# A change to a kernel

A Trainium2 kernel in raw Bass. Each change is traced through the code before it is run; then its result is given, and at the end why.

## The inputs

From the reference program:

~~~python
D_MODEL = 1024
BATCH = 1
SEQ = 256
DEPTH = 2
CHUNK = 64
Q_BLOCK = 128
HEAD_DIM = 64
RMS_EPS = 1e-6
A_HEADS = 4
A_V_DIM = 2 * HEAD_DIM
B_HEADS = 8
IDX_HEADS = 4
IDX_DIM = HEAD_DIM
TOPK_MAX = 256
C_HEADS = D_MODEL // HEAD_DIM
C_LEFT_CHUNKS = 8
C_BAND = (C_LEFT_CHUNKS + 1) * CHUNK
C_REL_CLIP = 128
T5_BUCKETS = 32
T5_MAX_DIST = 1024
T5_HEADS = A_HEADS + B_HEADS
N_GROUPS = 4
EXPERTS_PER_GROUP = 8
N_EXPERTS = N_GROUPS * EXPERTS_PER_GROUP
EXPERT_TOPK = 2
D_EXPERT = D_MODEL // 2
N_EVEN = (DEPTH + 1) // 2
N_ODD = DEPTH // 2
AB_WIDTHS = (A_HEADS * 2 * HEAD_DIM, A_HEADS * 2 * HEAD_DIM, A_HEADS * A_V_DIM,
             B_HEADS * HEAD_DIM, HEAD_DIM, HEAD_DIM, IDX_HEADS * IDX_DIM, IDX_DIM, IDX_HEADS)
AB_SPLITS = tuple(sum(AB_WIDTHS[:i + 1]) for i in range(len(AB_WIDTHS) - 1))
AB_IN = sum(AB_WIDTHS)
AB_OUT = A_HEADS * A_V_DIM + B_HEADS * HEAD_DIM
NEG = -1e30
kernel_name = "hybrid_chunk_causal_diff_dsa_band_hmoe"
def setup_inputs(seed: int = 0) -> dict:
    key = jax.random.key(seed)
    ks = jax.random.split(key, 20)
    f32 = jnp.float32
    def nrm(k, shape, fan_in):
        return jax.random.normal(k, shape, f32) * (fan_in ** -0.5)
    def gain(k, shape):
        return 1.0 + 0.02 * jax.random.normal(k, shape, f32)
    return {
        "x": jax.random.normal(ks[0], (BATCH, SEQ, D_MODEL), f32),
        "t5_bias": 0.2 * jax.random.normal(ks[1], (T5_BUCKETS, T5_HEADS), f32),
        "ln_mix": gain(ks[2], (DEPTH, D_MODEL)),
        "ln_ffn": gain(ks[3], (DEPTH, D_MODEL)),
        "ln_final": gain(ks[4], (D_MODEL,)),
        "ab_w_in": nrm(ks[5], (N_EVEN, D_MODEL, AB_IN), D_MODEL),
        "ab_w_out": nrm(ks[6], (N_EVEN, AB_OUT, D_MODEL), AB_OUT),
        "diff_lambda": 0.1 * jax.random.normal(ks[7], (N_EVEN, 4, HEAD_DIM), f32),
        "diff_subln": gain(ks[8], (N_EVEN, A_V_DIM)),
        "c_w_in": nrm(ks[9], (N_ODD, D_MODEL, 3 * C_HEADS * HEAD_DIM), D_MODEL),
        "c_w_out": nrm(ks[10], (N_ODD, C_HEADS * HEAD_DIM, D_MODEL), C_HEADS * HEAD_DIM),
        "c_rel_bias": 0.2 * jax.random.normal(ks[11], (N_ODD, 2 * C_REL_CLIP + 1, C_HEADS), f32),
        "moe_w_rg": nrm(ks[12], (DEPTH, D_MODEL, N_GROUPS), D_MODEL),
        "moe_b_rg": 0.01 * jax.random.normal(ks[13], (DEPTH, N_GROUPS), f32),
        "moe_w_re": nrm(ks[14], (DEPTH, D_MODEL, N_EXPERTS), D_MODEL),
        "moe_b_re": 0.01 * jax.random.normal(ks[15], (DEPTH, N_EXPERTS), f32),
        "moe_w_gate": nrm(ks[16], (DEPTH, N_EXPERTS, D_MODEL, D_EXPERT), D_MODEL),
        "moe_w_up": nrm(ks[17], (DEPTH, N_EXPERTS, D_MODEL, D_EXPERT), D_MODEL),
        "moe_w_down": nrm(ks[18], (DEPTH, N_EXPERTS, D_EXPERT, D_MODEL), D_EXPERT),
    }
def setup_inputs(seed=0):
    import zlib
    import numpy as np
    out = dict(_drawn_inputs(seed))
    spreads = {}
    factors = {'ln_final': 2.867, 'moe_b_rg': 7.136, 'moe_b_re': 2.922}
    for name, (base, spread) in spreads.items():
        noise = np.random.default_rng([zlib.crc32(name.encode()), seed]).standard_normal(out[name].shape)
        drawn = base * np.exp(spread * noise) if base else spread * noise
        out[name] = __import__('jax').numpy.asarray(drawn.astype(out[name].dtype))
    for name, factor in factors.items():
        out[name] = (out[name] * factor).astype(out[name].dtype)
    return out
~~~

## The kernel

This version passes the check below. Parts that the changes do not touch are left out, as marked.

~~~python
from contextlib import ExitStack
import numpy as np
import concourse.bass as bass
from concourse import mybir
FP32 = mybir.dt.float32
INT32 = mybir.dt.int32
ALU = mybir.AluOpType
ACT = mybir.ActivationFunctionType
AX = mybir.AxisListType
P = 128
SEQ, D, DEPTH = 256, 1024, 2
NT = SEQ // P
NK = D // P
CHUNK = 64
EPS = 1e-6
A_HEADS, B_HEADS, C_HEADS, IDX_HEADS, HD = 4, 8, 16, 4, 64
# ... lines 17 to 23 left out
GROUPS, PER_GROUP, TOP_EXPERTS = 4, 8, 2
EXPERTS = GROUPS * PER_GROUP
F = D // 2
NF = F // P
ROUTES = GROUPS + EXPERTS
CW = 256
# ... lines 30 to 37 left out
AT_ONCE = 2
SLOTS = P // AT_ONCE
PAIRS = EXPERTS // AT_ONCE
MAX_PASSES = SEQ // SLOTS
# ... lines 42 to 44 left out
UP_CHUNKS = 4
KPU = NK // UP_CHUNKS
CHUNKS = 2 * UP_CHUNKS + NF
BL = SEQ + P - 1
BW = BL + 1
PICKS = NT * AT_ONCE
UNITS = 16
# ... lines 52 to 57 left out
ROUND = PLACES // (PLACES - CHUNKS)
# ... lines 59 to 88 left out
def events(layer):
# ... lines 90 to 103 left out
    return out + [("step", n, None) for n in range(step, UNITS + FLUSH)]
# ... lines 105 to 110 stand in the diff
AREA = SLOTS * (AT_ONCE + 1)
COPIES = AT_ONCE * NT
FIRST_COPIES = 1 + NK // PER_BANK * (COPIES - 1)
# ... lines 114 to 122 left out
def build(nc, x, x_turned, gain0, t5, ln_mix, ln_ffn, ln_final, ab_in, ab_out, lam, subln, c_in, c_out, rel,
          w_rg, b_rg, w_re, b_re, w_gate, w_up, w_down, consts, hot_t5, hot_rel, out):
    ctx = ExitStack()
    with ctx:
        def sb(name, shape, dt=FP32):
            return ctx.enter_context(nc.sbuf_tensor(name, shape, dt))
        def sem(name):
            return ctx.enter_context(nc.semaphore(name))
# ... lines 131 to 137 left out
        mix = sb("mix", [P, 6144])
        gain_att = sb("gain_att", [P, D + ATT * 2 * SEQ])
        wr = sb("wr", [P, NK, ROUTES])
        br_gain = sb("br_gain", [P, DEPTH * ROUTES + 2 * DEPTH * NK])
        br = br_gain[:, 0:DEPTH * ROUTES].rearrange("p (l n) -> p l n", l=DEPTH)
        drop0 = sb("drop0", [P, P])
        sm = sb("sm", [P, 128])
        more_passes = sb("more_passes", [1, 1], INT32)
        PS = ctx.enter_context(nc.psum_tensor("PS", [P, 8, 512], FP32))
        bounce = nc.dram_tensor("bounce", [DEPTH, C_HEADS, BW], FP32, kind="Internal")
        wo = places[:, CHUNKS:PLACES, :].rearrange("p c (k n) -> p c k n", n=D)
        xn = acts[:, 0:NT * D].rearrange("p (t n) -> p t n", t=NT)
        xT = acts[:, NT * D:2 * NT * D].rearrange("p (k n) -> p k n", k=NK)
        kon = acts[:, 2 * NT * D:2 * NT * D + 3 * P + SEQ]
        sorted_x = [acts[:, NT * D:2 * NT * D], acts[:, 0:NT * D]]
        gain = gain_att[:, 0:D]
        att = gain_att[:, D:].rearrange("p (u a n) -> p u a n", u=ATT, a=2)
        ident = kon[:, 0:P]
        before = kon[:, P:2 * P]
        ones = kon[:, 2 * P:3 * P]
        def at(base, *shape):
            n = int(np.prod(shape))
            ap = mix[:, base:base + n]
            if len(shape) == 2:
                ap = ap.rearrange("p (a b) -> p a b", b=shape[1])
            if len(shape) == 3:
                ap = ap.rearrange("p (a b c) -> p a b c", b=shape[1], c=shape[2])
            return ap
# ... lines 166 to 177 left out
        qkC = at(0, 16, SEQ)
        vC = at(4096, NT, D)
# ... lines 180 to 186 stand in the diff
        rank = at(4096, NT, EXPERTS)
        comb = at(4160, NT, EXPERTS)
        tables = at(4224, 3, MAX_PASSES * EXPERTS).bitcast(INT32)
        hid = at(4608, F)
        hidT = gain_att[:, SLOT_W:SLOT_W + F].rearrange("p (a b) -> p a b", a=NF)
        lg = at(4608, NT, ROUTES)
# ... lines 193 to 199 stand in the diff
        now_slots = drop0[:, 8:8 + SLOTS]
# ... lines 201 to 210 left out
        rstd = sm[:, 2:4]
        half = sm[:, 4:12]
# ... lines 213 to 220 left out
        gain_col = br_gain[:, DEPTH * ROUTES:DEPTH * ROUTES + 2 * DEPTH * NK]
        left = sm[:, 112:114]
# ... lines 223 to 228 stand in the diff
            n = once(i, c)
# ... lines 230 to 245 left out
        s_xud, s_xua, s_xs = sem("x_gained_dve"), sem("x_gained_act"), sem("x_scaled")
        s_dg, s_rb, s_rbs = sem("rstd_diagonal"), sem("rstd_rows"), sem("rstd_rows_sb")
        s_known = sem("counts_copied")
        s_wrg = sem("router_gained")
        s_hturn, s_hgain = sem("h_turned"), sem("h_gained")
        s_gain, s_ss, s_ms, s_rs, s_xn = sem("gain_in"), sem("squares"), sem("mean_sq"), sem("rstd"), sem("normed")
# ... lines 252 to 257 left out
        s_tp, s_pt, s_pv, s_out = sem("p_turned"), sem("pT_ready"), sem("pv_done"), per_layer("out_read")
# ... lines 259 to 262 left out
        s_h = sem("residual")
        s_wr, s_br = per_layer("router_in"), sem("router_bias_in")
        s_lg, s_rd, s_re, s_ch, s_rk = (sem("route_logits"), sem("route_diff"), sem("route_exp"), sem("chosen"), sem("ranked"))
        s_go = per_layer("routed")
        s_used = per_layer("chunks_used")
        s_now, s_pk, s_pw = per_layer("columns_copied"), sem("picked"), per_layer("pick_weighted")
        s_wt, s_base = sem("weights_known"), sem("bases_known")
        s_g, s_xa, s_xd = sem("gathered"), sem("gathered_act"), sem("gathered_dve")
        s_xg, s_pkt, s_pkT = per_layer("xg_ready"), per_layer("pick_turned"), per_layer("pickT_ready")
        s_si, s_hi = per_layer("silu_ready"), per_layer("hidden_ready")
        s_ht, s_hT = per_layer("hid_turned"), per_layer("hidT_ready")
# ... lines 274 to 280 stand in the diff
        block = ctx.enter_context(nc.Block())
# ... lines 282 to 287 left out
        def _(sp):
# ... lines 289 to 336 left out
            for l in range(DEPTH):
# ... lines 338 to 363 left out
                if l == 0:
                    sp.wait_ge(s_ssa, 3 * 4)
                for c in range(OUT_CHUNKS + 1, OUT_CHUNKS + 1 + IN_BIAS):
                    chunk(l, KEPT, KEPT, c)
                for m in range(OUT_CHUNKS):
                    sp.wait_ge(s_od[l], 3 + m + 1)
# ... lines 370 to 376 stand in the diff
                    chunk(l, 1, 1, c)
                for i in range(2, 2 * ROUND):
                    for c in range(0, CHUNKS, 2):
                        if once(i, c) is None:
                            sp.wait_ge(s_used[l], used_before(i, c + 1))
                            two_chunks(l, i, i, c)
                sp.wait_ge(s_go[l], 1)
                trips = sp.snap(sp.value_load(more_passes[0:1, 0:1], min_val=0, max_val=MAX_PASSES - 1) * PAIRS + PAIRS)
                with sp.Fori(0, trips // ROUND - 2) as g:
                    for i in range(2 * ROUND, 3 * ROUND):
# ... lines 387 to 393 stand in the diff
            sp.wait_ge(s_final, 16 * 2 * NT)
        @block.gpsimd
        def _(pool):
            pool.memset(half, -0.5).then_inc(s_half, 1)
# ... lines 398 to 407 left out
            for l in range(DEPTH):
# ... lines 409 to 422 left out
                pool.tensor_tensor(wr[:, :, :], wr[:, :, :], gain_col[:, (DEPTH + l) * NK:(DEPTH + l + 1) * NK].unsqueeze(2)
                                   .broadcast_to((P, NK, ROUTES)), ALU.mult).then_inc(s_wrg, 1)
                for t in range(NT):
                    rstd_of(2 * l + 1, t)
                def pick_rows(i, first=False):
# ... lines 428 to 434 stand in the diff
                    if not first:
                        pool.wait_ge(s_pkt[l], i)
# ... lines 437 to 457 left out
            for t in range(NT):
                pool.wait_ge(s_ss, 2 * DEPTH * NT + 1 + t)
                pool.tensor_scalar(ssq_eps[:, t:t + 1], ssq[:, 2 * t:2 * t + 1], EPS, None, ALU.add).then_inc(s_ms, 1)
                pool.wait_ge(s_ms, 2 * DEPTH * NT + 2 * t + 1)
                pool.wait_ge(s_ss, 2 * DEPTH * NT + 3 + t)
                pool.tensor_tensor(ssq_eps[:, t:t + 1], ssq[:, 2 * t + 1:2 * t + 2], ssq_eps[:, t:t + 1], ALU.add).then_inc(s_ms, 1)
                pool.wait_ge(s_ms, 2 * DEPTH * NT + 2 * t + 2)
# ... lines 465 to 475 stand in the diff
                act.wait_ge(s_turn, 4 * j + 2 * t + 2)
                act.activation(xT[:, 4:8, t * P:(t + 1) * P], PS[:, 2 * t + 1].rearrange("p (k n) -> p k n", k=4), ACT.Copy)\
# ... lines 478 to 517 left out
            def mixer(l):
                for what, n, _ in events(l):
# ... lines 520 to 529 left out
                    elif what == "spread":
                        spread_copy()
# ... lines 532 to 539 stand in the diff
                            exps(l, n)
# ... lines 541 to 559 left out
            act.activation(rstd_rows, PS[:, 0, 0:SEQ], ACT.Copy).then_inc(s_rbs, 1)
            act.wait_ge(s_vec, 2)
            act.activation(rows_rel, PS[0:C_HEADS, 5, 0:BW], ACT.Copy).then_inc(s_vecsb, 1)
            act.wait_ge(s_lred, 2)
# ... lines 564 to 571 stand in the diff
                        act.activation(xT[:, 2:4, t * P:(t + 1) * P], PS[:, 2 * t + 1, 0:2 * P].rearrange("p (k n) -> p k n", k=2),
                                       ACT.Copy).then_inc(s_ta, 1)
# ... lines 574 to 580 left out
                for t in range(NT):
                    act.wait_ge(s_h, 4 * l + 2 * t + 2)
                    squares(2 * l + 1, t, mix[:, (4 + t) * D:(5 + t) * D])
# ... lines 584 to 596 stand in the diff
                    return [entry_of(i, e, j) for j in range(3)]
                def ranges(entries, ready, blocks=slice(0, NK), first_of_all=False):
                    for e in range(AT_ONCE):
                        first, to, second = entries[e]
                        for t, start, at_col in ((0, first, e * SLOTS), (1, second, to + e * SLOTS)):
                            src = acts[:, bass.ds(start + (NT * D if t == 0 else 0), NK * SEQ)].rearrange("p (b n) -> p b n", b=NK)
                            dst = mix[:, bass.ds(at_col, NK * AREA)].rearrange("p (b n) -> p b n", b=NK)
                            if not (first_of_all and e == t == 0):
                                act.wait_ge(s_xg[l], ready + 2 * e + t)
                            act.activation(dst[:, blocks, 0:SLOTS], src[:, blocks, 0:SLOTS], ACT.Copy).then_inc(s_xg[l], 1)
                def first_ranges(to0, first1, to1, second1):
                    def dst(at_col, ks):
                        return mix[:, bass.ds(at_col, NK * AREA)].rearrange("p (b n) -> p b n", b=NK)[:, ks, 0:SLOTS]
# ... lines 610 to 612 left out
                    act.activation(xg[:, :, 0:SLOTS], sorted_x[0].rearrange("p (b n) -> p b n", b=NK)[:, :, 0:SLOTS], ACT.Copy)\
                        .then_inc(s_xg[l], 1)
                    for b in range(NK // PER_BANK):
                        ks = slice(b * PER_BANK, (b + 1) * PER_BANK)
# ... lines 617 to 649 stand in the diff
                act.wait_ge(s_base, 3 * l + 2)
                to0, first1 = entry_of(0, 0, 1), entry_of(0, 1, 0)
# ... lines 652 to 656 left out
                act.wait_ge(s_base, 3 * l + 3)
# ... lines 658 to 670 stand in the diff
                with act.Fori(0, trips - (ROUND + LAST)) as i:
                    experts(i + ROUND)
# ... lines 673 to 690 left out
        def _(dve):
            chain = [0]
            def link(ins):
                chain[0] += 1
                ins.then_inc(s_dve, 1)
# ... lines 696 to 702 stand in the diff
                dve.wait_ge(s_turn, 4 * j + 2 * t + 1)
                dve.tensor_copy(xT[:, 0:4, t * P:(t + 1) * P], PS[:, 2 * t].rearrange("p (k n) -> p k n", k=4)).then_inc(s_td, 1)
# ... lines 705 to 795 left out
            def residual(l, q):
                t, n = q // 2, q % 2
# ... lines 798 to 816 stand in the diff
                return group[:, t].unsqueeze(2).broadcast_to((P, GROUPS, PER_GROUP))
# ... lines 818 to 827 stand in the diff
                link(dve.tensor_tensor_scan(upg[:, t], group[:, t], group[:, t], 0.0, ALU.add, ALU.max))
# ... lines 829 to 843 left out
            def weights(l, t, known=None):
# ... lines 845 to 855 left out
                ins = dve.tensor_tensor(ge(comb[:, t]), by_expert(t), ee.unsqueeze(1).broadcast_to((P, GROUPS, PER_GROUP)), ALU.mult)
                if known is None:
                    link(ins)
                else:
                    ins.then_inc(known, 1)
            def picks(l, t):
                dve.wait_ge(s_rk, 2 * NT * l + 2 * t + 1)
# ... lines 863 to 876 stand in the diff
                    link(dve.tensor_scalar(tables[0:1, 1, cols], part, float(SLOTS), None, ALU.min))
                    link(dve.tensor_scalar(part, known[0:1, 0, 0:EXPERTS], -1.0, float(SLOTS * j), ALU.mult, ALU.add))
# ... lines 879 to 891 left out
            def passes(l):
                link(dve.tensor_tensor(total, known[:, 0, 0:EXPERTS], known[:, 1, 0:EXPERTS], ALU.add))
                link(dve.tensor_reduce(mxc, total, AX.X, ALU.max))
                for j in range(1, MAX_PASSES):
                    link(dve.tensor_scalar(stp[:, j:j + 1], mxc, float(SLOTS * j), None, ALU.is_gt))
                link(dve.tensor_reduce(stp[:, 0:1], stp[:, 1:MAX_PASSES], AX.X, ALU.add))
                later_entries()
                dve.tensor_copy(more_passes[:, :], stp[0:1, 0:1]).then_inc(s_go[l], 1)
# ... lines 900 to 906 stand in the diff
                dve.wait_ge(s_xt[k // 2], 16)
                dve.tensor_scalar(x_gained[:, k], x_raw[:, k], gain_col[:, k:k + 1], None, ALU.mult).then_inc(s_xud, 1)
# ... lines 909 to 929 left out
            for l in range(DEPTH):
# ... lines 931 to 946 left out
                residual(l, 0)
# ... lines 948 to 980 stand in the diff
                trips = dve.snap(more * PAIRS + PAIRS)
# ... lines 982 to 988 stand in the diff
                    dve.wait_ge(s_sca[l], n + 1)
                    dve.tensor_tensor(h[:, t, cols], PS[:, Y_BANK[q]], h[:, t, cols], ALU.add).then_inc(s_add[l], 1)
# ... lines 991 to 1001 left out
                if l + 1 < DEPTH:
# ... lines 1003 to 1009 stand in the diff
                scaled(2 * DEPTH, t, slice(512 * t, 512 * t + 512))
        @block.tensor
        def _(pe):
            mm = nc.tensor.matmul
# ... lines 1014 to 1154 left out
            def out_part(l, q, part, signal=False):
                t, b = q // 2, q % 2
                for m in part:
                    k = m if q == 3 else OUT_ORDER[l][m]
                    if q == 0:
                        pe.wait_ge(s_place[l][CHUNKS + k // KPC], 16)
                    if l:
                        src = qkC[:, k]
                    else:
                        src = qB[:, k - 4] if k >= 4 else xT[:, k]
                    last = mm(PS[:, OUT_BANK[q]], src[:, t * P:(t + 1) * P], wo[:, k // KPC, k % KPC, 512 * b:512 * b + 512],
                              start=(m == 0), stop=(m == NK - 1))
                    if q == 3 and m % KPC == KPC - 1:
                        last.then_inc(s_od[l], 1)
                    elif m == NK - 1:
                        last.then_inc(s_od[l], 1)
# ... lines 1171 to 1209 left out
            def route(l, t, ks=range(NK)):
                if t == 0:
                    pe.wait_ge(s_wrg, l + 1)
                for k in ks:
                    if k == 0:
# ... lines 1215 to 1226 stand in the diff
                mm(PS[:, 4, o:o + EXPERTS], before, chose_before[:, t, 0:EXPERTS], start=True, stop=False)
                mm(PS[:, 4, o:o + EXPERTS], ones, chose_before[:, t, EXPERTS:2 * EXPERTS], start=False, stop=True).then_inc(s_rk, 1)
                mm(PS[:, 5, o:o + 2 * EXPERTS + 1], ones, chose_before[:, t], start=True, stop=True).then_inc(s_rk, 1)
            def gather(l, t, banks=range(NK // PER_BANK)):
                pe.wait_ge(s_pk, NT * l + t + 1)
                for b in banks:
                    bank = GATHER_BANK[t][b]
                    if bank == 5:
# ... lines 1235 to 1241 stand in the diff
                    if once(n, c) is not None:
                        pe.wait_ge(s_once[once(n, c)], (AT_ONCE if once(n, c) == 0 else 1) * 16 * (l + 1))
                    else:
                        pe.wait_ge(s_place[l][signal_of(n, c)], rounds * (16 * (ROUND * CHUNKS // PLACES)) + 16 * loads(l, n, c))
                def up_chunk(i, first, n, rounds, c):
                    part = c // UP_CHUNKS
                    if first and c == 0:
                        pe.wait_ge(s_xa, NK // PER_BANK * (l + 1))
                    if first and 0 < c < NK // PER_BANK - 1:
                        gather(l, 1, [c + 1])
                    if first and c < UP_CHUNKS:
                        pe.wait_ge(s_xg[l], 3 * c + 4)
                    if not first and c == 0:
                        pe.wait_ge(s_xg[l], i * COPIES + FIRST_COPIES)
                    if not first and c == UP_CHUNKS:
                        pe.wait_ge(s_pkT[l], i)
                    chunk_there(n, c, rounds)
                    w = [slot(n, c, e).rearrange("p (k n) -> p k n", k=KPU) for e in range(AT_ONCE)]
                    for kk in range(KPU):
                        k = c % UP_CHUNKS * KPU + kk
                        for e in range(AT_ONCE):
                            last = mm(PS[e * SLOTS:(e + 1) * SLOTS, 2 + part, :], xg[:, k, e * SLOTS:(e + 1) * SLOTS],
                                      w[e][:, kk, :], start=(k == 0), stop=(k == NK - 1))
                    last.then_inc(s_used[l], 1)
                def down_chunk(n, rounds, k):
                    chunk_there(n, 2 * UP_CHUNKS + k, rounds)
                    w = [slot(n, 2 * UP_CHUNKS + k, e) for e in range(AT_ONCE)]
                    for b in range(2):
                        for e in range(AT_ONCE):
                            last = mm(PS[e * SLOTS:(e + 1) * SLOTS, 6 + b, :], hidT[:, k, e * SLOTS:(e + 1) * SLOTS],
                                      w[e][:, 512 * b:512 * b + 512], start=(k == 0), stop=(k == NF - 1))
                    last.then_inc(s_used[l], 1)
                def scatter(q, first=False, final=False):
                    t, b = q // 2, q % 2
                    last = mm(PS[:, Y_BANK[q]], pickT[:, t], ye[:, 512 * b:512 * b + 512], start=first, stop=final)
                    if final:
                        last.then_inc(s_sca[l], 1)
                def ye_there(i):
                    pe.wait_ge(s_ya[l], i + 1)
                    pe.wait_ge(s_yd[l], i + 1)
                    pe.wait_ge(s_pkT[l], i + 1)
                def last_pair(i, n, rounds):
                    for c in range(2 * UP_CHUNKS):
                        up_chunk(i, False, n, rounds, c)
                        if c == 1:
                            ye_there(i - 1)
# ... lines 1288 to 1305 stand in the diff
                                chunk_there(n, 2 * UP_CHUNKS + k, rounds)
                            for e in range(AT_ONCE):
                                last = mm(PS[e * SLOTS:(e + 1) * SLOTS, 6 + b, :], hidT[:, k, e * SLOTS:(e + 1) * SLOTS],
                                          slot(n, 2 * UP_CHUNKS + k, e)[:, 512 * b:512 * b + 512], start=False, stop=(k == NF - 1))
# ... lines 1310 to 1337 stand in the diff
                pe.wait_ge(s_go[l], 1)
                more = pe.value_load(more_passes[0:1, 0:1], min_val=0, max_val=MAX_PASSES - 1)
                rounds = pe.snap(more * (PAIRS // ROUND) + (PAIRS // ROUND - 2))
# ... lines 1341 to 1358 left out
            for l in range(DEPTH):
# ... lines 1360 to 1374 left out
                else:
                    pe.wait_ge(s_out[l], UNITS)
                out_part(l, 2, range(NK))
                pe.wait_ge(s_h, 4 * l + 2)
# ... lines 1379 to 1387 stand in the diff
                turns[0] += 1
                route(l, 1, range(NK // 2))
                pe.wait_ge(s_h, 4 * l + 4)
# ... lines 1391 to 1399 stand in the diff
        "c_w_out", "c_rel_bias", "moe_w_rg", "moe_b_rg", "moe_w_re", "moe_b_re", "moe_w_gate", "moe_w_up", "moe_w_down"]
def shape_constants():
    import math
    consts = np.zeros((P, 3 * P + SEQ), np.float32)
# ... lines 1404 to 1410 stand in the diff
    n = np.abs(dist)
# ... lines 1412 to 1451 left out
~~~

## The check

Each version is built for the chip and then run in the instruction-level simulator with its race detector on. The run must end, and the outputs must be finite and agree with the reference within bounds. A version can fail by a data race, a semaphore race, a deadlock, NaN or inf, wrong values, a read of memory that it has not written, or a refusal by the build. The simulator fills memory that was never written with NaN and refuses most reads of bytes that still belong to an earlier tile.

## Change 1, to the kernel above

~~~diff
--- before.py
+++ after.py
@@ -105,6 +105,7 @@
 OUT_ORDER = ([4, 5, 6, 7, 0, 1, 2, 3], [0, 1, 2, 3, 4, 5, 6, 7])
 EARLY = 4
 BLANK = 8
+KEPT_AT_WORK = 3
 OUT_BANK = (6, 7, 4, 5)
 GATHER_BANK = ((0, 1, 2, 3), (6, 7, 4, 5))
 PER_BANK = 2
@@ -180,7 +181,6 @@
         xg = at(0, NK, AREA)
         ye = at(2560, D)
         pick = at(2560, NT, SEQ)
-        logT = at(2560 + SEQ, NT, P)
         known = at(3072, NT, 2 * EXPERTS + 1)
         pickw = at(3584, NT, AT_ONCE * SLOTS)
         pickT = at(3840, NT, P)
@@ -193,7 +193,7 @@
         prod = at(4680, NT, EXPERTS)
         rsm = at(4744, 192)
         chose_before = at(4936, NT, 2 * EXPERTS + 1)
-        late, both, early = (at(5066 + 2 * j, NT) for j in range(3))
+        late, both, apart = (at(5066 + 2 * j, NT) for j in range(3))
         rd_g, re_g, rd_e, re_e = (rsm[:, o:o + NT * n].rearrange("p (t n) -> p t n", t=NT)
                                   for o, n in ((0, GROUPS), (8, GROUPS), (16, PER_GROUP), (32, PER_GROUP)))
         now, now_w = (drop0[:, o:o + NT * AT_ONCE].rearrange("p (t n) -> p t n", t=NT) for o in (0, 4))
@@ -223,6 +223,8 @@
         ssq, ssq_eps = sm[:, 120:124], sm[:, 124:126]
         spare = sm[:, 114:116]
         in_v, out_v = [ab_in, c_in], [ab_out, c_out]
+        def ffn_gain(l, k):
+            return gain_col[:, (DEPTH + l) * NK + k:(DEPTH + l) * NK + k + 1]
         def place(p):
             return places[:, p, :]
         def whole(i, c):
@@ -274,7 +276,6 @@
         s_ya, s_yd = per_layer("ye_act"), per_layer("ye_dve")
         s_sca, s_add = per_layer("scattered"), per_layer("added")
         s_left = sem("left_down")
-        s_lT, s_lc = sem("route_products"), sem("route_copied")
         s_dve, s_final = sem("dve_chain"), sem("final_out")
         def raw_rows(l, heads):
             return bass.AP(bounce, l * C_HEADS * BW, [[1, P], [BW, heads], [1, SEQ]])
@@ -370,7 +371,6 @@
                     chunk(l, 1, 1, m)
                 sp.wait_ge(s_ss, 2 * (2 * l + 1) + 2)
                 chunk(l, KEPT, KEPT, OUT_CHUNKS)
-                sp.wait_ge(s_xn, NT * l + 2)
                 chunk(l, KEPT, KEPT, OUT_CHUNKS + 1 + IN_BIAS)
                 for c in range(OUT_CHUNKS, CHUNKS):
                     sp.wait_ge(s_used[l], used_before(1, c))
@@ -387,7 +387,7 @@
                         for c in range(0, CHUNKS, 2):
                             sp.wait_ge(s_used[l], g * (ROUND * CHUNKS) + used_before(i, c + 1))
                             two_chunks(l, (g * ROUND + i) % PAIRS, i, c)
-            for q, signal, count in ((0, s_xn, DEPTH * NT + 1), (1, s_xua, NK // 2 + 1), (3, s_xn, DEPTH * NT + 2)):
+            for q, signal, count in ((0, s_xn, 1), (1, s_xua, NK // 2 + 1), (3, s_xn, 2)):
                 t, cols = q // 2, slice(q % 2 * D // 2, (q % 2 + 1) * D // 2)
                 sp.wait_ge(signal, count)
                 sp.dma_start(out[0, t * P:(t + 1) * P, cols], xn[:, t, cols]).then_inc(s_final, 16)
@@ -428,7 +428,7 @@
                     experts = bass.ds(i % PAIRS * AT_ONCE, AT_ONCE)
                     if not first:
                         pool.wait_ge(s_pw[l], i * PICKS)
-                    pool.tensor_copy(now, rank[:, :, experts]).then_inc(s_now[l], 1)
+                    pool.tensor_tensor(now, rank[:, :, experts], rank[:, :, experts], ALU.add).then_inc(s_now[l], 1)
                     pool.tensor_copy(now_w, comb[:, :, experts]).then_inc(s_now[l], 1)
                     pool.tensor_copy(now_slots, kon[:, bass.ds(i // PAIRS * SLOTS + 3 * P, SLOTS)]).then_inc(s_now[l], 1)
                     pool.wait_ge(s_now[l], i * 3 + 3)
@@ -465,11 +465,8 @@
                 pool.tensor_tensor(rstd[:, t:t + 1], ssq_eps[:, t:t + 1], half[:, 0:1], ALU.pow).then_inc(s_rs, 1)
         @block.scalar
         def _(act):
-            gains = [ln_ffn[0:1], ln_ffn[1:2], ln_final.rearrange("(a d) -> a d", a=1)]
-            def load_gain(n):
-                if n:
-                    act.wait_ge(s_xn, NT * n)
-                act.dma_start(gain, gains[n].broadcast_to((P, D))).then_inc(s_gain, 16)
+            def load_gain():
+                act.dma_start(gain, ln_final.rearrange("(a d) -> a d", a=1).broadcast_to((P, D))).then_inc(s_gain, 16)
             def squares(n, t, junk):
                 act.activation(junk, h[:, t], ACT.Square, accum_out=ss[:, t:t + 1]).then_inc(s_ss, 1)
             def turn_copy(j, t):
@@ -532,8 +529,6 @@
                     elif what == "index":
                         index_relu(n)
                     elif what == "step":
-                        if n == 0 and l:
-                            act.wait_ge(s_xn, NT * l)
                         if 2 <= n <= UNITS + 1:
                             probs_copy(l, n - 2)
                         if n < UNITS:
@@ -564,8 +559,6 @@
             act.activation(lsum[:, 2:4], lsum[:, 0:2], ACT.Exp).then_inc(s_lexp, 1)
             for l in range(DEPTH):
                 mixer(l)
-                act.wait_ge(s_pv, UNITS * l + UNITS)
-                load_gain(l)
                 if l == 0:
                     for t in range(NT):
                         act.wait_ge(s_turn, 2 * t + 2)
@@ -584,13 +577,15 @@
                     turn_copy(l + 1, t)
                     if t:
                         counts_copy(0)
-                    act.wait_ge(s_lT, NT * l + t + 1)
-                    act.activation(logT[0:ROUTES, t], PS[0:ROUTES, 6 + t, 0:P], ACT.Copy).then_inc(s_lc, 1)
                     if t == 0:
                         exps_of(0)
                 def gathered_copy(b):
                     act.wait_ge(s_g, NK * l + b + 1)
-                    act.activation(sorted_x[0][:, b * 512:(b + 1) * 512], PS[:, GATHER_BANK[0][b]], ACT.Copy).then_inc(s_xa, 1)
+                    for kk in range(PER_BANK):
+                        k = b * PER_BANK + kk
+                        ins = act.activation(sorted_x[0][:, k * SEQ:(k + 1) * SEQ], PS[:, GATHER_BANK[0][b], kk * SEQ:(kk + 1) * SEQ], ACT.Copy,
+                                             scale=ffn_gain(l, k))
+                    ins.then_inc(s_xa, 1)
                 def entry_of(i, e, j):
                     return act.value_load(tables[0:1, j, bass.ds(i * AT_ONCE + e, 1)], min_val=0, max_val=(SEQ, SLOTS, SEQ)[j])
                 def entries_of(i, e):
@@ -617,33 +612,43 @@
                         bank = PS[:, GATHER_BANK[1][b]]
                         act.wait_ge(s_g, NK * l + NK // PER_BANK + b + 1)
                         act.wait_ge(s_xg[l], 3 * b + 1)
-                        act.activation(dst(to0, ks), bank.rearrange("p (b n) -> p b n", b=PER_BANK)[:, :, 0:SLOTS], ACT.Copy).then_inc(s_xg[l], 1)
+                        for kk in range(PER_BANK):
+                            k = b * PER_BANK + kk
+                            ins = act.activation(mix[:, bass.ds(to0 + k * AREA, SLOTS)], bank[:, kk * SEQ:kk * SEQ + SLOTS], ACT.Copy,
+                                                 scale=ffn_gain(l, k))
+                        ins.then_inc(s_xg[l], 1)
                         act.wait_ge(s_xg[l], 3 * b + 2)
                         act.activation(dst(SLOTS, ks), sorted0(first1, ks), ACT.Copy).then_inc(s_xg[l], 1)
                         act.wait_ge(s_xg[l], 3 * b + 3)
                         for kk in range(PER_BANK):
                             ins = act.activation(mix[:, bass.ds(to1 + (b * PER_BANK + kk) * AREA + SLOTS, SLOTS)],
-                                                 bank[:, bass.ds(second1 + kk * SEQ, SLOTS)], ACT.Copy)
+                                                 bank[:, bass.ds(second1 + kk * SEQ, SLOTS)], ACT.Copy, scale=ffn_gain(l, b * PER_BANK + kk))
                         ins.then_inc(s_xg[l], 1)
                 def experts(i, first=False, final=False):
                     if not final:
                         entries = [entries_of(i + 1, e) for e in range(AT_ONCE)]
                     act.wait_ge(s_used[l], i * CHUNKS + UP_CHUNKS)
-                    if not first:
-                        act.wait_ge(s_ht[l], i)
+                    if first:
+                        act.wait_ge(s_wt, l + 1)
+                    else:
+                        act.wait_ge(s_ht[l], i + 1)
                     act.activation(hid, PS[:, 2], ACT.Silu).then_inc(s_si[l], 1)
-                    if not final:
+                    if not first and not final:
                         act.wait_ge(s_used[l], i * CHUNKS + 2 * UP_CHUNKS)
                         ranges(entries, i * COPIES + FIRST_COPIES)
-                    for half in range(2 if final else 0):
+                    for half in range(2 if first or final else 0):
                         ks = slice(half * NF // 2, (half + 1) * NF // 2)
-                        act.wait_ge(s_ht[l], i + 1 + half)
+                        act.wait_ge(s_ht[l], i + (1 if first else 2) + half)
                         act.activation(hidT[:, ks], PS[:, 2 + half, half * F // 2:(half + 1) * F // 2].rearrange("p (k n) -> p k n", k=NF // 2),
                                        ACT.Copy).then_inc(s_hT[l], 1)
+                    if first:
+                        ranges(entries, FIRST_COPIES)
                     if final:
                         act.wait_ge(s_left, l + 1)
+                    elif first:
+                        act.wait_ge(s_used[l], CHUNKS)
                     else:
-                        act.wait_ge(s_ht[l], i + 1)
+                        act.wait_ge(s_ht[l], i + 2)
                         act.activation(hidT, PS[:, 2].rearrange("p (k n) -> p k n", k=NF), ACT.Copy).then_inc(s_hT[l], 1)
                         act.wait_ge(s_used[l], i * CHUNKS + CHUNKS)
                     act.activation(ye[:, 0:512], PS[:, 6], ACT.Copy).then_inc(s_ya[l], 1)
@@ -658,13 +663,13 @@
                 second1 = act.value_load(tables[0:1, 2, 1:2], min_val=0, max_val=P)
                 first_ranges(to0, first1, to1, second1)
                 act.activation(sm[:, 126:127], half[:, 0:1], ACT.Silu)
-                act.wait_ge(s_go[l], 1)
                 experts(0, first=True)
                 for n in range(1, ROUND):
                     experts(n)
+                act.wait_ge(s_go[l], 1)
                 if l + 1 == DEPTH:
                     act.wait_ge(s_used[l], KEPT * CHUNKS + OUT_CHUNKS + ONCE)
-                    load_gain(DEPTH)
+                    load_gain()
                 act.wait_ge(s_go[l], 1)
                 more = act.value_load(more_passes[0:1, 0:1], min_val=0, max_val=MAX_PASSES - 1)
                 trips = act.snap(more * PAIRS + PAIRS)
@@ -696,7 +701,7 @@
                 dve.wait_ge(s_dve, chain[0])
             def scaled(n, t, cols=slice(0, D)):
                 dve.wait_ge(s_rs, 2 * n + t + 1)
-                dve.wait_ge(s_gain, 16 * (DEPTH + 1))
+                dve.wait_ge(s_gain, 16)
                 dve.scalar_tensor_tensor(xn[:, t, cols], h[:, t, cols], rstd[:, t:t + 1], gain[:, cols], ALU.mult, ALU.mult)\
                     .then_inc(s_xn, 1)
             def turn_copy(j, t):
@@ -798,19 +803,13 @@
                 dve.wait_ge(s_od[l], q + 1 if q < 3 else 3 + OUT_CHUNKS)
                 dve.tensor_tensor(h[:, t, 512 * n:512 * n + 512], PS[:, OUT_BANK[q]], h[:, t, 512 * n:512 * n + 512], ALU.add)\
                     .then_inc(s_h, 1)
-            def rescaled(l, t):
-                dve.wait_ge(s_h, 4 * l + 2 * t + 2)
-                dve.wait_ge(s_rs, 2 * (2 * l + 1) + t + 1)
-                dve.wait_ge(s_gain, 16 * (l + 1))
-                dve.scalar_tensor_tensor(xn[:, t], h[:, t], rstd[:, t:t + 1], gain, ALU.mult, ALU.mult).then_inc(s_xn, 1)
             rsm_view = lambda o, n: rsm[:, o:o + NT * n].rearrange("p (t n) -> p t n", n=n)
             group, upg = rsm_view(48, GROUPS), rsm_view(56, GROUPS)
             es, sel, t8 = rsm_view(64, PER_GROUP), rsm_view(80, PER_GROUP), rsm_view(96, 8)
             mor, sam, upe = rsm_view(112, PER_GROUP), rsm_view(128, PER_GROUP), rsm_view(144, PER_GROUP)
             gm, gs, em, es1, cnt, fac = (rsm[:, 160 + 2 * j:162 + 2 * j] for j in range(6))
-            mxc, stp = rsm[:, 180:181], rsm[:, 184:188]
+            mxc, stp, total = drop0[:, 108:109], drop0[:, 104:108], drop0[:, 72:72 + EXPERTS]
             chose = chose_before[:, :, 0:EXPERTS]
-            total = prod[:, 0]
             def ge(a):
                 return a.rearrange("p (g e) -> p g e", g=GROUPS)
             def by_expert(t):
@@ -818,10 +817,11 @@
             def route(l, t):
                 def col(a):
                     return a[:, t:t + 1]
+                dve.wait_ge(s_rs, 2 * (2 * l + 1) + t + 1)
                 dve.wait_ge(s_lg, NT * l + t + 1)
                 if t == 0:
                     dve.wait_ge(s_br, 16 * 4)
-                link(dve.scalar_tensor_tensor(lg[:, t], PS[:, 6 + t, P:P + ROUTES], rstd[:, t:t + 1], br[:, l], ALU.mult, ALU.add))
+                link(dve.scalar_tensor_tensor(lg[:, t], PS[:, 6 + t, 0:ROUTES], rstd[:, t:t + 1], br[:, l], ALU.mult, ALU.add))
                 link(dve.tensor_reduce(col(gm), lg[:, t, 0:GROUPS], AX.X, ALU.max))
                 dve.tensor_scalar(rd_g[:, t], lg[:, t, 0:GROUPS], col(gm), None, ALU.subtract).then_inc(s_rd, 1)
                 link(dve.tensor_scalar(group[:, t], lg[:, t, 0:GROUPS], col(gm), None, ALU.is_equal))
@@ -863,14 +863,13 @@
                 link(dve.scalar_tensor_tensor(prod[:, t], PS[:, 4, t * P:t * P + EXPERTS], 1.0, chose[:, t], ALU.add, ALU.mult,
                                               accum_out=both[:, t:t + 1]))
                 link(dve.tensor_reduce(late[:, t:t + 1], prod[:, t], AX.X, ALU.max))
-                link(dve.tensor_tensor(early[:, t:t + 1], both[:, t:t + 1], late[:, t:t + 1], ALU.subtract))
-                iota = kon[:, 3 * P:3 * P + SEQ]
-                link(dve.tensor_scalar(pick[:, t], iota, late[:, t:t + 1], None, ALU.is_equal))
-                dve.scalar_tensor_tensor(pick[:, t], iota, early[:, t:t + 1], pick[:, t], ALU.is_equal, ALU.add).then_inc(s_pk, 1)
+                link(dve.scalar_tensor_tensor(apart[:, t:t + 1], late[:, t:t + 1], 2.0, both[:, t:t + 1], ALU.mult, ALU.subtract))
+                link(dve.tensor_scalar(pick[:, t], kon[:, 3 * P:3 * P + SEQ], both[:, t:t + 1], 0.0, ALU.subtract, ALU.max))
+                dve.tensor_scalar(pick[:, t], pick[:, t], apart[:, t:t + 1], rstd[:, t:t + 1], ALU.is_equal, ALU.mult).then_inc(s_pk, 1)
             def later_entries():
                 for j in range(1, MAX_PASSES):
                     cols = slice(j * EXPERTS, (j + 1) * EXPERTS)
-                    part = prod[0:1, 1]
+                    part = total[0:1]
                     dve.tensor_scalar(tables[0:1, 0, cols], known[0:1, 0, EXPERTS:2 * EXPERTS], float(SLOTS * j), float(SEQ),
                                       ALU.add, ALU.min)
                     link(dve.tensor_scalar(part, known[0:1, 0, 0:EXPERTS], -float(SLOTS * j), 0.0, ALU.add, ALU.max))
@@ -900,7 +899,10 @@
             def gathered_copy(l, b):
                 dve.wait_ge(s_g, NK * l + NK // PER_BANK + b + 1)
                 dve.wait_ge(s_xg[l], 3 * b + 4)
-                dve.tensor_copy(sorted_x[1][:, b * 512:(b + 1) * 512], PS[:, GATHER_BANK[1][b]]).then_inc(s_xd, 1)
+                ks = (DEPTH + l) * NK + b * PER_BANK
+                dve.tensor_tensor(sorted_x[1][:, b * 512:(b + 1) * 512].rearrange("p (k n) -> p k n", k=PER_BANK),
+                                  PS[:, GATHER_BANK[1][b]].rearrange("p (k n) -> p k n", k=PER_BANK),
+                                  gain_col[:, ks:ks + PER_BANK].unsqueeze(2).broadcast_to((P, PER_BANK, SEQ)), ALU.mult).then_inc(s_xd, 1)
             dve.memset(drop0[:, :], 0.0).then_inc(s_blank, 1)
             dve.wait_ge(s_gcol, 16)
             for k in range(0, NK, 2):
@@ -948,33 +950,33 @@
                 residual(l, 1)
                 residual(l, 2)
                 turn_copy(l + 1, 0)
-                rescaled(l, 0)
+                dve.wait_ge(s_rs, 2 * (2 * l + 1) + 1)
                 link(dve.memset(chose_before[:, :, EXPERTS:EXPERTS + 1], 0.0))
                 route(l, 0)
                 turn_copy(l + 1, 1)
                 residual(l, 3)
                 picks(l, 0)
-                rescaled(l, 1)
                 route(l, 1)
                 picks(l, 1)
                 ranks(l)
                 for b in range(NK // PER_BANK):
                     gathered_copy(l, b)
-                passes(l)
-                def experts(i, final=False):
+                def experts(i, first=False, final=False):
                     dve.wait_ge(s_used[l], i * CHUNKS + 2 * UP_CHUNKS)
                     dve.wait_ge(s_si[l], i + 1)
-                    if final:
+                    if first or final:
                         for half in range(2):
                             fs = slice(half * F // 2, (half + 1) * F // 2)
                             dve.tensor_tensor(hid[:, fs], PS[:, 3, fs], hid[:, fs], ALU.mult).then_inc(s_hi[l], 1)
                     else:
                         dve.tensor_tensor(hid, PS[:, 3], hid, ALU.mult).then_inc(s_hi[l], 1)
                     dve.wait_ge(s_pkt[l], i + 1)
-                    dve.tensor_copy(pickT, PS[:, 2 if final else 3, 0:NT * P].rearrange("p (t n) -> p t n", t=NT)).then_inc(s_pkT[l], 1)
+                    dve.tensor_copy(pickT, PS[:, 2 if first or final else 3, 0:NT * P].rearrange("p (t n) -> p t n", t=NT)).then_inc(s_pkT[l], 1)
+                    if first:
+                        passes(l)
                     dve.wait_ge(s_used[l], i * CHUNKS + CHUNKS)
                     dve.tensor_copy(ye[:, 512:1024], PS[:, 7]).then_inc(s_yd[l], 1)
-                experts(0)
+                experts(0, first=True)
                 experts(1)
                 dve.wait_ge(s_go[l], 1)
                 more = dve.value_load(more_passes[0:1, 0:1], min_val=0, max_val=MAX_PASSES - 1)
@@ -982,7 +984,7 @@
                 with dve.Fori(0, trips - (PEELED + LAST)) as i:
                     experts(i + PEELED)
                 for n in range(LAST, 0, -1):
-                    experts(trips - n, n == 1)
+                    experts(trips - n, final=(n == 1))
                 def summed(n):
                     q = LAST_ADDED[n]
                     t, cols = q // 2, slice(512 * (q % 2), 512 * (q % 2) + 512)
@@ -1003,7 +1005,7 @@
                     for q in range(1, 4):
                         gained_turn(q)
                 dve.wait_ge(s_add[l], 4)
-            dve.wait_ge(s_gain, 16 * (DEPTH + 1))
+            dve.wait_ge(s_gain, 16)
             for t in range(NT):
                 cols = slice(512 * (1 - t), 512 * (1 - t) + 512)
                 dve.tensor_tensor(xn[:, t, cols], h[:, t, cols], gain[:, cols], ALU.mult).then_inc(s_hgain, 1)
@@ -1215,12 +1217,9 @@
                         pe.wait_ge(s_td, turns[0])
                     if k == NK // 2:
                         pe.wait_ge(s_ta, turns[0])
-                    last = mm(PS[0:ROUTES, 6 + t, 0:P], wr[:, k, :], xT[:, k, t * P:(t + 1) * P], start=(k == 0), stop=(k == NK - 1))
+                    last = mm(PS[:, 6 + t, 0:ROUTES], xT[:, k, t * P:(t + 1) * P], wr[:, k, :], start=(k == 0), stop=(k == NK - 1))
                 if NK - 1 in ks:
-                    last.then_inc(s_lT, 1)
-            def route_back(l, t):
-                pe.wait_ge(s_lc, NT * l + t + 1)
-                nc.tensor.transpose(PS[:, 6 + t, P:P + ROUTES], logT[0:ROUTES, t], ident[0:ROUTES, 0:ROUTES]).then_inc(s_lg, 1)
+                    last.then_inc(s_lg, 1)
             def ranks(l, t):
                 pe.wait_ge(s_ch, NT * l + t + 1)
                 o = t * P
@@ -1235,7 +1234,7 @@
                         pe.wait_ge(s_known, NT * (l + 1))
                     for kk in range(PER_BANK):
                         k = b * PER_BANK + kk
-                        last = mm(PS[:, bank, kk * SEQ:(kk + 1) * SEQ], xn[:, t, k * P:(k + 1) * P], pick[:, t], start=True, stop=True)
+                        last = mm(PS[:, bank, kk * SEQ:(kk + 1) * SEQ], h[:, t, k * P:(k + 1) * P], pick[:, t], start=True, stop=True)
                     last.then_inc(s_g, 1)
             def experts(l):
                 def chunk_there(n, c, rounds):
@@ -1288,18 +1287,18 @@
                         if c % 2:
                             scatter(c // 2)
                     for half in range(2):
-                        pe.wait_ge(s_hi[l], i + 1 + half)
+                        pe.wait_ge(s_hi[l], i + 2 + half)
                         for k in range(half * NF // 2, (half + 1) * NF // 2):
                             last = nc.tensor.transpose(PS[:, 2 + half, k * P:(k + 1) * P], hid[:, k * P:(k + 1) * P], ident)
                         last.then_inc(s_ht[l], 1)
-                    pe.wait_ge(s_hT[l], i + 1)
+                    pe.wait_ge(s_hT[l], i + 2)
                     down_chunk(n, rounds, 0)
                     pe.wait_ge(s_pw[l], i * PICKS + PICKS)
                     for t in range(NT):
                         last = nc.tensor.transpose(PS[:, 2, t * P:(t + 1) * P], pickw[:, t], ident)
                     last.then_inc(s_pkt[l], 1)
                     down_chunk(n, rounds, 1)
-                    pe.wait_ge(s_hT[l], i + 2)
+                    pe.wait_ge(s_hT[l], i + 3)
                     for b in range(2):
                         for k in range(NF // 2, NF):
                             if b == 0:
@@ -1310,28 +1309,43 @@
                         if b == 0:
                             last.then_inc(s_left, 1)
                     last.then_inc(s_used[l], NF // 2)
-                def pair(i, n, rounds=0, first=False, second=False):
+                def first_pair():
                     for c in range(2 * UP_CHUNKS):
-                        up_chunk(i, first, n, rounds, c)
-                    if not first:
-                        ye_there(i - 1)
-                        scatter(0, second)
-                        scatter(1, second)
-                    pe.wait_ge(s_hi[l], i + 1)
+                        up_chunk(0, True, 0, 0, c)
+                    for half in range(2):
+                        pe.wait_ge(s_hi[l], 1 + half)
+                        for k in range(half * NF // 2, (half + 1) * NF // 2):
+                            last = nc.tensor.transpose(PS[:, 2 + half, k * P:(k + 1) * P], hid[:, k * P:(k + 1) * P], ident)
+                        last.then_inc(s_ht[l], 1)
+                    for k in range(NF):
+                        if k % 2 == 0:
+                            pe.wait_ge(s_hT[l], 1 + k // 2)
+                        down_chunk(0, 0, k)
+                        if k == 0:
+                            pe.wait_ge(s_pw[l], PICKS)
+                            for t in range(NT):
+                                last = nc.tensor.transpose(PS[:, 2, t * P:(t + 1) * P], pickw[:, t], ident)
+                            last.then_inc(s_pkt[l], 1)
+                def pair(i, n, rounds=0, second=False):
+                    for c in range(2 * UP_CHUNKS):
+                        up_chunk(i, False, n, rounds, c)
+                    ye_there(i - 1)
+                    scatter(0, second)
+                    scatter(1, second)
+                    pe.wait_ge(s_hi[l], i + 2)
                     for k in range(NF):
                         last = nc.tensor.transpose(PS[:, 2, k * P:(k + 1) * P], hid[:, k * P:(k + 1) * P], ident)
                     last.then_inc(s_ht[l], 1)
-                    if not first:
-                        scatter(2, second)
-                        scatter(3, second)
+                    scatter(2, second)
+                    scatter(3, second)
                     pe.wait_ge(s_pw[l], i * PICKS + PICKS)
                     for t in range(NT):
                         last = nc.tensor.transpose(PS[:, 3, t * P:(t + 1) * P], pickw[:, t], ident)
                     last.then_inc(s_pkt[l], 1)
-                    pe.wait_ge(s_hT[l], i + 1)
+                    pe.wait_ge(s_hT[l], i + 2)
                     for k in range(NF):
                         down_chunk(n, rounds, k)
-                pair(0, 0, first=True)
+                first_pair()
                 pair(1, 1, second=True)
                 for n in range(2, ROUND):
                     pair(n, n)
@@ -1379,9 +1393,7 @@
                 turn(0)
                 out_part(l, 3, [0])
                 route(l, 0)
-                out_part(l, 3, [1])
-                route_back(l, 0)
-                out_part(l, 3, [2, 3])
+                out_part(l, 3, [1, 2, 3])
                 pe.wait_ge(s_h, 4 * l + 3)
                 half_turn(1, 0)
                 out_part(l, 3, range(4, NK))
@@ -1391,9 +1403,10 @@
                 half_turn(1, 1)
                 ranks(l, 0)
                 route(l, 1, range(NK // 2, NK))
-                route_back(l, 1)
                 gather(l, 0)
                 ranks(l, 1)
+                for _ in range(KEPT_AT_WORK):
+                    mm(PS[:, GATHER_BANK[1][0], 0:SEQ], ones, pick[:, 0], start=True, stop=True)
                 gather(l, 1, range(2))
                 experts(l)
 _INS = ["x", "x_turned", "gain_column", "t5_bias", "ln_mix", "ln_ffn", "ln_final", "ab_w_in", "ab_w_out", "diff_lambda", "diff_subln", "c_w_in",
@@ -1404,7 +1417,7 @@
     consts[:, 0:P] = np.eye(P)
     consts[:, P:2 * P] = np.triu(np.ones((P, P)), 1)
     consts[:, 2 * P:3 * P] = 1
-    consts[:, 3 * P:] = 1 + np.arange(SEQ)
+    consts[:, 3 * P:] = 2 * (1 + np.arange(SEQ))
     j = np.append(np.arange(BL)[::-1], BL)
     dist = np.minimum(j, BL - 1) - (SEQ - 1)
     half, exact, far = BUCKETS // 2, BUCKETS // 4, 1024
~~~

### Trace

1. The hunks, in order.
 - `KEPT_AT_WORK = 3` is new. `logT` goes, and `early` becomes `apart` on the same columns 5068+.
 - `ffn_gain` reads `gain_col`. `s_lT` and `s_lc` go, and SP loses a wait on `s_xn`.
 - The final waits on `s_xn` drop to 1 and 2. Pool doubles `rank` into `now`.
 - `load_gain` runs once only. Act's gathered and first-range copies scale by the gain.
 - Act, DVE and PE split the first pair's `hid`/`hidT` in halves; `s_hi`, `s_ht` and `s_hT` shift by one. `passes` moves inside the first DVE `experts`; its scratch moves to `drop0`.
 - `rescaled` goes. DVE `route` reads `PS[:, 6 + t, 0:ROUTES]`. `picks` is rewritten.
 - DVE `gathered_copy` multiplies by the gain. PE routes without a transpose, gathers from `h`, and adds three matmuls into bank 6.
 - `consts[:, 3 * P:]` doubles.

2. Gain loads. Does any wait still count the removed loads? `scaled` and the tail both wait for `s_gain` 16, and the only printed load gives 16. Printed `s_xn` increments now come only from `scaled`, two in all, and SP asks for 1 and 2. The counts agree.

3. Router shape. `mm(PS[:, 6 + t, 0:ROUTES], xT[...], wr[:, k, :])` has K = 128, M = 128 tokens and N = 36. Output rows are tokens, so DVE reads `[128, 36]` and scales by `rstd[:, t:t+1]`. Does `rstd` exist by then? `dve.wait_ge(s_rs, 2 * (2 * l + 1) + t + 1)` was added to `route`, which closes it. TensorE takes SBUF operands and writes PSUM, as required.

4. Gather from `h`. With `xn = h * rstd * gain` gone, `rstd` must enter through `pick` and the gain through the copies. For t = 0, Act multiplies block k by `ffn_gain(l, k)`, a [P, 1] scalar; for t = 1, DVE multiplies by `gain_col[:, ks:ks + PER_BANK]`. After gathering, partitions are the features of block k, so a per-partition gain fits. `(DEPTH + l) * NK + k` is the same index that Pool uses for `wr`. Act's three range writes per bank use the gain where they read the bank, while `sorted0` was already scaled. Scaling is applied once on each path.

5. The rewritten `picks`. First, the iota is now 2, 4, ..., 512. The old code marked two columns per token: `iota == late` and `iota == early`, with `both = late + early`. The new code forms `apart = late * 2.0 - both = late - early`. Then `pick = max(iota - both, 0.0)`, and the last instruction sets `pick = (pick == apart) * rstd`.

6. Does this mark both columns? Take a token with early = 10, late = 50, so both = 60 and apart = 40. At column value v the subtract gives 2v - 60. For v = 50 it gives 40, `max` leaves 40, equality holds and `rstd` is stored. For v = 10 it gives -40, and `ALU.max` with 0.0 gives 0. Zero is not 40, so 0 is stored. No other v gives 40. Only the late column is marked.

7. Could the missing column be harmless? `picks` reads the ranks of both chosen experts, since TOP_EXPERTS is 2 and `accum_out=both` sums the two products. Two matmuls place the routes of one t into `SEQ` = 256 columns, 128 tokens with two each; the old code added the second equality for exactly that. The gather is `mm(..., h[...], pick[:, t], start=True, stop=True)`, so an unmarked column of the bank becomes a zero vector. Those zeros are copied to `sorted_x`, then to `xg`, and the expert gives silu(0) * 0 = 0 for the slot. The scatter through `pickw` adds weight times 0. Each token loses the contribution of its lower-ranked column, in both layers. The values remain finite.

8. Can the tokens with an early column escape? `late` is the maximum of the products, and distinct routes have distinct positions, so apart > 0 for every token with two choices. The loss is on every schedule and for every such token.

9. Pool's doubled `now = rank + rank` meets `now_slots` cut from the doubled iota, so slot matching by equality keeps its scale. This does not undo step 6.

10. Semaphore counts with two halves in pair 0. `s_hi` reaches 2 after pair 0 and 3 after pair 1, where `pair` waits for i + 2 = 3. `s_ht` is likewise 2, and Act's wait before writing `hid` for i = 1 is 2. `s_hT` is 2, then 3. A middle pair i = 5 waits for 7, equal to 2 + 5. The last pair waits for i + 2 and i + 3, and gives two. No cycle appears; `passes` follows the first `pickT` copy and Act's `s_go` wait comes after its unrolled pairs.

11. Added matmuls: `mm(PS[:, GATHER_BANK[1][0], 0:SEQ], ones, pick[:, 0])` writes bank 6. DVE's read of bank 6 in `route(l, 0)` is linked before `picks(l, 0)`, whose `s_pk` PE awaited in `gather(l, 0)`. `gather(l, 1)` overwrites the region with `start=True`. Closed.

12. Bank 2 in pair 0: PE transposes `pickw` into `PS[:, 2]` after `s_hT` 1, and DVE copies it under `s_pkT`. Pair 1 begins `up_chunk` in bank 2 with the wait `s_xg[l] >= COPIES + FIRST_COPIES`, while the `s_pkT` wait stands only at `c == UP_CHUNKS`. Does anything order the copy first? Act's `ranges` follow `s_ht` 2, not DVE. Three down chunks lie between on PE, twelve matmuls of 512 columns, but the Trainium skill's PSUM page asks for semaphore guarding by bank and quadrant. This remains an exposure whose ordering rests on time in the printed lines; `chunk_there` hangs on SP lines partly left out.

13. Weighing. The loss of the early column is certain on every schedule and changes every token's MoE output by a whole expert's share. The bank 2 exposure of step 12 is possible and would show only if the copy were late or the detector judged it unordered. The forecast is finite outputs that disagree with the reference.

Verdict before the run: it gives wrong values (chance of passing: 3 in 100).

### Result

The version failed with a data race.

~~~text
PsumBankConflict: PSUM bank conflict (core 0): PE WRITE(PS) and the earlier Activation READ(PS) both use PSUM bank 5, partitions 0-31, and nothing orders them: the earlier instruction is Activation instruction #104 and engine PE is only synchronized with Activation instructions through #103.
Prior Instruction I-1257 : ACT Activation wait:S[ranked]>=2 out=[dt.float32@mix_set+3072:[[6144, 128], [1, 65]]] in=[dt.float32@PS_set+2560:[[4096, 128], [1, 65]], 0, 1, 0] func=ActivationFunctionType.Copy  update:S[counts_copied]++1
Current Instruction I-5524 :  PE Matmult out=[dt.float32@PS_set+2688:[[4096, 128], [1, 65]]] in=[dt.float32@mix_set+5001:[[6144, 128], [1, 65]], dt.float32@acts_set+4352:[[4736, 128], [1, 128]]] start_tensor_calc=True stop_tensor_calc=True tile_size=(128, 128) tile_position=(0, 0)  update:S[ranked]++1
~~~

## Trying a fix

The prior line is Act's `counts_copy(0)`, #104, reading bank 5 columns 0-64 (2560 = 5 * 512); the current one is PE's `ranks(l, 1)`, writing from column 128 (2688). PE knows Act only through #103. The removed `route_back(l, 1)` waited for `s_lc` 2, posted after that copy; deleting it lost the order. `ranks` must wait for `s_known` at `NT * l + t`, directly before its bank 5 write, the only one exposed.

The same slip stands in bank 2, as step 12 feared: pair 1 overwrites it without awaiting DVE's first `pickT` copy. A wait for `s_pkT` 1 supplies that.

Independently, steps 5 to 8 hold that `ALU.max` with 0.0 drops the early column. Since the iota is doubled, it differs from `both` by plus or minus `apart`, so an absolute value is needed.

~~~diff
--- before.py
+++ after.py
@@ -865,5 +865,6 @@
                 link(dve.tensor_reduce(late[:, t:t + 1], prod[:, t], AX.X, ALU.max))
                 link(dve.scalar_tensor_tensor(apart[:, t:t + 1], late[:, t:t + 1], 2.0, both[:, t:t + 1], ALU.mult, ALU.subtract))
-                link(dve.tensor_scalar(pick[:, t], kon[:, 3 * P:3 * P + SEQ], both[:, t:t + 1], 0.0, ALU.subtract, ALU.max))
+                link(dve.tensor_scalar(pick[:, t], kon[:, 3 * P:3 * P + SEQ], both[:, t:t + 1], None, ALU.subtract))
+                link(dve.scalar_tensor_tensor(pick[:, t], pick[:, t], -1.0, pick[:, t], ALU.mult, ALU.max))
                 dve.tensor_scalar(pick[:, t], pick[:, t], apart[:, t:t + 1], rstd[:, t:t + 1], ALU.is_equal, ALU.mult).then_inc(s_pk, 1)
             def later_entries():
@@ -1226,4 +1227,6 @@
                 mm(PS[:, 4, o:o + EXPERTS], before, chose_before[:, t, 0:EXPERTS], start=True, stop=False)
                 mm(PS[:, 4, o:o + EXPERTS], ones, chose_before[:, t, EXPERTS:2 * EXPERTS], start=False, stop=True).then_inc(s_rk, 1)
+                if t:
+                    pe.wait_ge(s_known, NT * l + t)
                 mm(PS[:, 5, o:o + 2 * EXPERTS + 1], ones, chose_before[:, t], start=True, stop=True).then_inc(s_rk, 1)
             def gather(l, t, banks=range(NK // PER_BANK)):
@@ -1328,4 +1331,6 @@
                             last.then_inc(s_pkt[l], 1)
                 def pair(i, n, rounds=0, second=False):
+                    if second:
+                        pe.wait_ge(s_pkT[l], 1)
                     for c in range(2 * UP_CHUNKS):
                         up_chunk(i, False, n, rounds, c)
~~~

Act's first count copy depends only on `ranks(l, 0)` and earlier work, and DVE's first `pickT` copy only on pair 0, so neither new wait closes a cycle. The larger of a difference and its negation is exact for these integers and marks both columns. The remaining risk is another order that the removed `s_xn` or `s_lc` waits supplied to left-out lines, or an overlap behind the moved `passes`. A pass is more likely than not. Chance of passing: 70 in 100.

The patched version passed the check.

The run confirms the three hunks together, not any one alone, and the patched version was not run on a chip. The patch cures the fault: bank 5 is written after the counts copy, and both columns are marked. Bank 2 is not quite the same slip: no wait was deleted there. The first pair's `pickw` transposes moved from bank 3 to bank 2, while the `s_pkT` wait stayed at `c == UP_CHUNKS`, the first write of bank 3. The new wait keeps DVE's first `pickT` copy apart from pair 1's first up chunks, an overlap that was the exposure itself. The patch also adds one DVE instruction per `picks`. That pair's wait at `c == UP_CHUNKS` becomes redundant.

## Why change 1 failed

The Trainium skill's PSUM page gives the deciding rule: accesses by two engines to one bank and quadrant must be ordered, even at disjoint columns. Before the change the `logT` copy, issued by Act after the counts copy, carried that order to PE.

On a chip an overlap raises `PSUM_COLLISION` and the read mostly returns wrong data; whether the two overlap in time is not run.

The second rule is arithmetic: an equality that has to find two values placed evenly about `both` needs the size of the difference, and `ALU.max` with 0.0 keeps only one sign.

The trace in hindsight. Step 1 recorded "`s_lT` and `s_lc` go", yet no step listed what the deleted `s_lc` wait ordered, and none visited the bank 5 write in `ranks(l, 1)`. Step 3 treated the new router form as shape and `rstd` only; step 11 checked bank 6 alone. The printed code offered a hint: `gather` guards bank 5 with `pe.wait_ge(s_known, NT * (l + 1))`, while `ranks` had only `s_ch`.

Step 6's conclusion holds: the early column is lost. No run showed that fault by itself, since the race ended the first run and the patch mended both. Step 13 therefore forecast wrong values without having found the earlier failure, and its verdict is false: the run ended in a data race.

Step 1's "the same columns 5068+" is a slip: 5068 and 5069 hold `both`, and `apart` starts at 5070, where `early` did. Step 7's "Two matmuls" is a miscount: `gather` issues NK = 8 matmuls for one t, two to a bank; its conclusion does not rest on that number. Step 12's bank 2 exposure was not run alone either: the printed lines did not close it, and the patched version orders it with the wait for `s_pkT`.

To carry over. When a change deletes a stage together with its semaphore, list every earlier instruction on the signalling engine that the deleted wait also covered. Then check what those instructions touch against the waiting engine's next conflicting access that no other wait orders: SBUF by bytes, PSUM by bank and quadrant rather than by column. When a buffer moves to another bank, check that its wait now stands before the next access to that bank.
